# A change to a kernel

A Trainium2 kernel in raw Bass. Each change is traced through the code before it is run; then its result is given, and at the end why.

## The inputs

From the reference program:

~~~python
D_MODEL = 1024
BATCH = 1
SEQ = 512
DEPTH = 2
GLA_HEADS = 4
GLA_DK = 64
GLA_DV = 128
GLA_GATE_RANK = 16
GLA_GATE_TEMP = 16.0
GLA_CHUNK = 64
NSA_HEADS = 8
NSA_KV_GROUPS = 2
NSA_HPG = NSA_HEADS // NSA_KV_GROUPS
NSA_DH = 64
NSA_CMP_BLOCK = 32
NSA_CMP_STRIDE = 16
NSA_CMP_HIDDEN = 128
NSA_SEL_BLOCK = 64
NSA_TOPN = 16
NSA_WINDOW = 512
NSA_QBLOCK = 128
NSA_BRANCHES = 3
SGU_WIDTH = 2 * D_MODEL
SGU_GROUPS = 8
SGU_CHUNK = 128
FFN_HIDDEN = 4 * D_MODEL
NORM_EPS = 1e-6
NEG_BIG = -1e30
POS_BIG = 1e30
EVEN_PROJ_SIZES = (GLA_HEADS * GLA_DK, GLA_HEADS * GLA_DK, GLA_HEADS * GLA_DV, GLA_GATE_RANK, GLA_HEADS * GLA_DV, NSA_HEADS * NSA_DH, NSA_KV_GROUPS * NSA_DH, NSA_KV_GROUPS * NSA_DH, NSA_KV_GROUPS * NSA_DH, NSA_KV_GROUPS * NSA_DH, NSA_KV_GROUPS * NSA_DH, NSA_KV_GROUPS * NSA_DH, NSA_HEADS * NSA_BRANCHES)
EVEN_PROJ_WIDTH = sum(EVEN_PROJ_SIZES)
EVEN_MIX_WIDTH = GLA_HEADS * GLA_DV + NSA_HEADS * NSA_DH
DEPTH_2 = 1
HEAD_DIM = 64
N_HEADS_B = 4
def setup_inputs(seed=0):
    out = dict(first_inputs(seed))
    for name, value in second_inputs(seed + 1).items():
        if name != "x":
            out[name + "_2"] = value
    return out
def setup_inputs(seed=0):
    import zlib
    import numpy as np
    out = dict(_drawn_inputs(seed))
    spreads = {}
    factors = {'nsa_gate_b': 4.701,
     'o_ln_g': 3.8,
     'o_ln_b': 8.0,
     'b_ada_2': 6.216,
     'norm_mix_2': 8.0,
     'norm_ffn_2': 8.0,
     'norm_final_2': 2.781}
    for name, (base, spread) in spreads.items():
        noise = np.random.default_rng([zlib.crc32(name.encode()), seed]).standard_normal(out[name].shape)
        drawn = base * np.exp(spread * noise) if base else spread * noise
        out[name] = jnp.asarray(drawn.astype(out[name].dtype))
    for name, factor in factors.items():
        out[name] = (out[name] * factor).astype(out[name].dtype)
    return out
~~~

## The kernel

This version passes the check below. Parts that the changes do not touch are left out, as marked.

~~~python
from contextlib import ExitStack
import numpy as np
import concourse.bass as bass
from concourse import mybir
F32 = mybir.dt.float32
F32R = mybir.dt.float32r
I32 = mybir.dt.int32
ALU = mybir.AluOpType
ACT = mybir.ActivationFunctionType
AX = mybir.AxisListType
P = 128
SEQ, D = 512, 1024
# ... lines 13 to 34 left out
    def link(self, instruction):
        instruction.then_inc(self.semaphore, 1)
        self.n = self.n + 1
        self.engine.wait_ge(self.semaphore, self.n)
    def enter(self, it, links):
        self.base, self.links = self.n, links
# ... lines 41 to 43 left out
class Stage:
    def __init__(self, first, count, unit, done, per):
        self.first, self.count, self.unit, self.done, self.per = first, count, unit, done, per
E_IN = ("small", "gq", "gk", "gv0", "kc", "gv1", "nq0", "nq1", "ks_kw", "vs_vw", "gr0", "gr1")
def plan():
    order = [("e_in", len(E_IN), 2), ("e_out", 4, 0),
             ("f0_up0", 6, 2), ("f0_down0", 6, 0), ("f0_up1", 6, 2), ("f0_down1", 6, 0),
             ("f0_up2", 4, 2), ("f0_down2", 4, 0),
             ("o_u0", 2, 2), ("o_v", 8, 2), ("o_u", 6, 2), ("o_out", 8, 0),
             ("f1_up0", 6, 2), ("f1_down0", 6, 0), ("f1_up1", 6, 2), ("f1_down1", 6, 0),
             ("f1_up2", 4, 2), ("f1_down2", 4, 0),
             ("s_qk", 6, 2), ("s_va", 3, 2), ("s_small", 1, 1), ("s_qkb", 2, 2), ("s_vb", 1, 2),
             ("s_gate", 8, 2), ("s_upa", 1, 8), ("s_upb", 1, 8), ("s_out", 4, 0),
             ("g_up0", 12, 2), ("g_down0", 6, 0), ("g_up1", 10, 2), ("g_down1", 5, 0)]
    stages, n, u, done = {}, 0, 0, 0
    for name, count, units in order:
        stages[name] = Stage(n, count, u, done, units or 1)
        n += count
        u += count * units
        done += count * units if units else count + 3
    return stages, n, u
def program(nc, A, out):
    S, N_TILES, N_UNITS = plan()
    TWO_PIECES = tuple(E_IN.index(name) for name in ("small", "ks_kw", "vs_vw"))
    ctx = ExitStack()
    def loaded(n):
        return 16 * (n // 2 + 1) + 16 * sum(t <= n and t % 2 == n % 2 for t in TWO_PIECES)
    def tiles(eng, stage, body):
        pairs = stage.count // 2
        if pairs > 1:
            with eng.Fori(0, pairs) as it:
                body(it * 2, 0, it)
                body(it * 2 + 1, 1, it)
        elif pairs:
            body(0, 0, 0)
            body(1, 1, 0)
        if stage.count % 2:
            body(stage.count - 1, 0, pairs)
    with ctx:
        def sb(name, shape, dt=F32):
            return ctx.enter_context(nc.sbuf_tensor(name, shape, dt))
        KB_ = 256
        arena = [0]
        def place(name, shape, at_kb, dt=F32):
            stack = ExitStack()
            if at_kb:
                arena[0] += 1
                stack.enter_context(nc.sbuf_tensor(f"pad{arena[0]}", [P, int(at_kb * KB_)], F32))
            t = stack.enter_context(nc.sbuf_tensor(name, shape, dt))
            stack.close()
            return t
        h = sb("h", [P, NT, D])
        w_raw = sb("w_raw", [P, 2, TILE])
        w_hi = sb("w_hi", [P, 2, TILE], F32R)
        w_lo = sb("w_lo", [P, 2, TILE], F32R)
        key_parts = place("key_parts", [P, 4, SEQ], 0, F32R)
        g1_row = sb("g1_row", [P, D])
# ... lines 101 to 106 stand in the diff
        col_mod = sb("col_mod", [P, 4, DK])
        small = sb("small", [P, 64])
        ss = sb("ss", [P, 16])
        rstd = sb("rstd", [P, 16])
        root = sb("root", [P, 17])
        neg_half = sb("neg_half", [P, 1])
        att_stat = sb("att_stat", [P, 2, 16])
        chunk_decay = sb("chunk_decay", [P, 2, 8])
        branch_gate = sb("branch_gate", [P, NT, NG_COLS])
        col_gain = cols[:, 0:48].rearrange("p (g k) -> p g k", g=6)
        c_col = cols[:, 48:56]
        b_ada_col = cols[:, 56:104]
        ln_g_col = cols[:, 104:120]
        ln_b_col = cols[:, 120:136]
        b_gate = cols[:, 136:138]
        gla_norm = cols[:, 138:142]
        cmp_pos = cols[:, 142:174].rearrange("p (x a) -> p x a", x=2)
        b_forget = sb("b_forget", [4, 1])
        f_pick = sb("f_pick", [P, 4], F32R)
        key_part_f = place("key_part_f", [P, SEQ], 0, F32R)
        f_row = sb("f_row", [P, SEQ])
        W_, M_, R_, E_, X_, Y_ = 0, 4, 20, 24, 34, 66
        work = place("work", [P, 2, SEQ], W_)
        const_rows = place("const_rows", [P, 3, P], W_)
        m = place("m", [P, NT, D], M_)
        row_gain = place("row_gain", [P, D], R_)
        x_hi = place("x_hi", [P, DK, SEQ], X_, F32R)
        x_lo = place("x_lo", [P, DK, SEQ], X_ + 16, F32R)
# ... lines 135 to 140 stand in the diff
        nq_s = place("nq_s", [P, 8, SEQ], Y_ + 16, F32R)
        key_parts_y = place("key_parts_y", [P, 2, SEQ], Y_ + 32, F32R)
        x_c = place("x_c", [P, 4, SEQ], Y_ + 36)
        o_gla = place("o_gla", [P, 4, SEQ], Y_ + 36)
        g_v = place("g_v", [P, NT, 512], Y_ + 44)
        v_sw = place("v_sw", [P, NT, 4, HD], Y_ + 52)
        k_end = place("k_end", [P, 2, SEQ], Y_ + 56.25)
        k_end_t = place("k_end_t", [P, 2, P], Y_ + 60.25)
        gla_mask = place("gla_mask", [P, P], Y_ + 61.25)
        key_part_k = place("key_part_k", [P, SEQ], Y_ + 60.25, F32R)
        cmp_one = place("cmp_one", [P, NT, 32], Y_ + 61.75)
        cmp_hid = place("cmp_hid", [P, 4, 32], Y_ + 62.25)
        k_cmp = place("k_cmp", [P, 2, 32], Y_ + 62.75)
        cmp_add = place("cmp_add", [P, NT, 32], Y_ + 63)
        cmp_x = [place("cmp_x_k", [P, 2, 8, 2, CMP_N], W_), place("cmp_x_v", [P, 2, 8, 2, CMP_N], M_)]
        cmp_rows = place("cmp_rows", [P, P], M_ + 4)
        v_cmp = place("v_cmp", [P, NT, 2, HD], W_)
        gn_sum = place("gn_sum", [P, SEQ], W_ + 2)
        key_hi = [[key_parts[:, 0, :], key_parts[:, 1, :]], [key_parts[:, 2, :], key_parts[:, 3, :]]]
        key_lo = [[key_parts_y[:, 0, :], key_parts_y[:, 1, :]], [key_part_f[:, :], key_part_k[:, :]]]
        cmp_w1 = [place("cmp_w1_k", [P, 16, P], E_), place("cmp_w1_v", [P, 16, P], Y_ + 8)]
        am = place("am", [P, 2, 2, P], E_ + 8)
        cum = place("cum", [P, 2, SEQ], M_)
        t1 = place("t1", [P, 2, SEQ], M_ + 4)
        state = place("state", [P, 2, 8, P], M_ + 8)
        gn_square = place("gn_square", [P, 4, SEQ], M_ + 8)
        cmp_p = place("cmp_p", [P, 8, NT, 32], M_)
        cmp_pt = place("cmp_pt", [P, 8, P], M_ + 4)
        w_gate = place("w_gate", [P, 256], R_)
        gate_rows = place("gate_rows", [P, NG_COLS], R_ + 1)
        cmp_w2 = place("cmp_w2", [P, 2, HD], R_ + 1.5)
        keep = place("keep", [P, SEQ], R_ + 2)
        n_causal = place("n_causal", [P, SEQ], R_ + 2)
        n_prob = place("n_prob", [P, 2, 2, SEQ], E_)
        n_prob_t = [place("n_prob_t0", [P, 2, SEQ], M_ + 8), place("n_prob_t1", [P, 2, SEQ], M_ + 12),
                    place("n_prob_t2", [P, 2, SEQ], Y_ + 56.25)]
        nsa_hi = place("nsa_hi", [P, 4, SEQ], Y_, F32R)
        nsa_lo = place("nsa_lo", [P, 4, SEQ], Y_ + 44, F32R)
        gla_hi = place("gla_hi", [P, 4, SEQ], X_, F32R)
        gla_lo = place("gla_lo", [P, 4, SEQ], X_ + 16, F32R)
        u_t = place("u_t", [P, 8, SEQ], M_)
        v_ln = place("v_ln", [P, NT, SGU], Y_ + 32)
        y_hi = place("y_hi", [P, 16, SEQ], Y_, F32R)
        y_lo = place("y_lo", [P, NT, SGU], Y_ + 32, F32R)
        w_s = place("w_s", [P, 8, P], E_)
        w_sum = place("w_sum", [P, 8, P], E_)
        w_st = place("w_st", [P, 8, P], E_ + 4)
        bn = place("bn", [P, NT, 4, 6], E_ + 8)
        mv = place("mv", [P, NT, 2], E_ + 8.75)
        b_s_row = place("b_s_row", [P, 8, P], R_)
        small_row = place("small_row", [P, P], E_ + 9)
        q_k = place("q_k", [P, 12, SEQ], Y_)
        gate_t = place("gate_t", [P, 2 * DK, SEQ], Y_)
        bias_near = place("bias_near", [P, SLOTS, 256], Y_ + 24)
        bias_far = place("bias_far", [P, 2, SLOTS, 224], Y_ + 28)
        q_kb = place("q_kb", [P, 4, SEQ], Y_ + 36)
        f_tmp = place("f_tmp", [P, SEQ], Y_ + 44)
        o_rows = place("o_rows", [P, 2, P], Y_ + 46)
# ... lines 199 to 207 left out
        col_no = place("col_no", [P, 260], Y_ + 48, I32)
# ... lines 209 to 217 left out
        ps = ctx.enter_context(nc.psum_tensor("ps", [P, 8, 512], F32))
# ... lines 219 to 253 left out
        f_made, f_sum, up_ready = sem("f_made"), sem("f_sum"), sem("up_ready")
# ... lines 255 to 261 left out
        ada_sum, ada_mm, ada_mod, c_ready = sem("ada_sum"), sem("ada_mm"), sem("ada_mod"), sem("c_ready")
# ... lines 263 to 308 left out
        ada_count = {(0, 0): 1, (1, 0): 2, (2, 0): 3, (2, 1): 4, (3, 0): 5, (4, 0): 6, (5, 0): 7, (5, 1): 8}
# ... lines 310 to 453 left out
            n = S["s_small"].first
            load(n, n % 2, [(by8(w_raw, n % 2)[:, :, 0:P], w_s2[:, :, FZ:FZ + P])])
            load_listed("s_qkb", w_s2, [QB, KB])
            load_listed("s_vb", w_s2, [VB])
            load_cols("s_gate", w_s2, GZA)
            load_rows("s_upa", w_ua, 0)
            load_rows("s_upb", w_ub, 0)
            load_rows("s_out", w_out2, 0)
            load_pairs("g_up0", w_g1, 0)
            row(A["norm_final_2"])
            load_rows("g_down0", w_g2, 0)
            load_pairs("g_up1", w_g1, 12)
            load_rows("g_down1", w_g2, 12)
            ends = [(t, slice(0, D)) for t in range(3)] + [(3, slice(0, D // 2)), (3, slice(D // 2, D))]
            for i, (t, cols) in enumerate(ends):
                sp.wait_ge(final_done, 5 if t == 3 else i + 1)
                sp.dma_start(out[0].rearrange("(t p) d -> p t d", p=P)[:, t, cols], m[:, t, cols]).then_inc(stored, 16)
            sp.wait_ge(stored, 16 * len(ends))
        @block.gpsimd
        def _(pool):
            chain = Chain(pool, pool_chain)
            nc.gpsimd.memset(ident[:, :], 0.0).then_inc(pool_chain, 1)
            nc.gpsimd.memset(causal[:, :], 0.0).then_inc(pool_chain, 1)
            nc.gpsimd.memset(gla_mask[:, :], 1.0).then_inc(pool_chain, 1)
            nc.gpsimd.memset(keep[:, :], 1.0).then_inc(pool_chain, 1)
            nc.gpsimd.memset(cmp_add[:, :, :], 0.0).then_inc(pool_chain, 1)
            nc.gpsimd.memset(cmp_one[:, :, :], 1.0).then_inc(pool_chain, 1)
            chain.n = 6
            chain.link(nc.gpsimd.memset(neg_half[:, :], -0.5))
            chain.link(nc.gpsimd.affine_select(out=ident[:, :], in_=ident[:, :], compare_op=ALU.not_equal, fill=1.0,
                                               base=0, pattern=[[-1, P]], channel_multiplier=1))
            chain.link(nc.gpsimd.affine_select(out=causal[:, :], in_=causal[:, :], compare_op=ALU.is_ge, fill=NEG,
                                               base=0, pattern=[[-1, P]], channel_multiplier=1))
            nc.gpsimd.memset(small[:, 22:23], EPS)
            nc.gpsimd.memset(ones[:, :], 1.0).then_inc(consts_made, 1)
            chain.link(nc.gpsimd.affine_select(out=gla_mask[:, :], in_=gla_mask[:, :], compare_op=ALU.is_ge, fill=0.0,
                                               base=0, pattern=[[1, P]], channel_multiplier=-1))
            chain.link(nc.gpsimd.affine_select(out=gla_mask[:, CH:P], in_=gla_mask[:, CH:P], compare_op=ALU.is_ge,
                                               fill=0.0, base=-CH, pattern=[[0, CH]], channel_multiplier=1))
            nc.gpsimd.memset(am[:, :, :, :], 0.0)
            nc.gpsimd.memset(cmp_hid[:, :, :], 0.0)
            nc.gpsimd.memset(small[:, 21:22], 4.0 * EPS)
            pool.wait_ge(w_hi_ready, 1)
            used = [by8(w_, 0)[:, :, P:2 * P] for w_ in (w_lo, w_raw, w_hi)]
            nc.gpsimd.tensor_tensor(used[0], used[1], used[2].bitcast(F32), ALU.subtract).then_inc(w_lo_ready, 1)
            for t in range(NT):
                for tile_, fill in ((cmp_add, NEG), (cmp_one, 0.0)):
                    nc.gpsimd.affine_select(out=tile_[:, t, :], in_=tile_[:, t, :], compare_op=ALU.is_ge, fill=fill,
                                            base=P * t - (CMP_BLOCK - 1), pattern=[[-CMP_STRIDE, 32]],
                                            channel_multiplier=1)
            nc.gpsimd.memset(keep[:, 0:SEQ:CH], 0.0).then_inc(e_masks, 1)
            pool.wait_ge(cmp_mm, 1)
            nc.gpsimd.memset(v_cmp[:, :, :, :], 0.0).then_inc(e_masks, 1)
            for hd in range(GLA_HEADS):
                pool.wait_ge(bank_free, 4 + DENSE_E + hd + 1)
                pool.wait_ge(gn_done, hd + 1)
                nc.gpsimd.tensor_tensor(o_gla[:, hd, :], o_gla[:, hd, :], e_t[:, 4 + hd, :], ALU.mult).then_inc(gla_value, 1)
# ... lines 511 to 517 stand in the diff
                        .then_inc(ada_loaded[s], 16)
                    if k:
                        ada_use(cc, k - 1)
                ada_use(cc, DK - 1)
            def ada_use(cc, k):
                s = k % 2
                ada_n[s] += 16
                pool.wait_ge(ada_loaded[s], ada_n[s])
                if k == 0:
                    chain.link(nc.gpsimd.tensor_scalar(ada_acc[:, cc % 2, :], ada_w[:, s, :], c_col[:, k:k + 1], None, ALU.mult))
                    return
                chain.link(nc.gpsimd.tensor_scalar(ada_w[:, s, :], ada_w[:, s, :], c_col[:, k:k + 1], None, ALU.mult))
# ... lines 530 to 535 stand in the diff
                ada_chunk(cc)
            pool.wait_ge(ws_loaded, 16)
            for g in range(8):
                last_ = nc.gpsimd.affine_select(out=w_s[:, g, :], in_=w_s[:, g, :], compare_op=ALU.is_ge,
                                                fill=0.0, base=0, pattern=[[-1, P]], channel_multiplier=1)
            last_.then_inc(s_masks, 1)
            for t in range(NT):
                pool.wait_ge(ln_stat, t + 1)
                chain.link(nc.gpsimd.tensor_scalar(mv[:, t, 1:2], mv[:, t, 1:2], EPS, None, ALU.add))
                nc.gpsimd.tensor_tensor(mv[:, t, 1:2], mv[:, t, 1:2], neg_half[:, 0:1],
                                        ALU.pow).then_inc(ln_rstd, 1)
            pool.wait_ge(h2_ready, 2 + h2_base("f1_0") + 6)
            for cc in range(3, 6):
                ada_chunk(cc)
            nc.gpsimd.iota(col_no[:, 0:256], pattern=[[1, 256]], base=0, channel_multiplier=0).then_inc(f_made, 1)
            nc.gpsimd.iota(col_no[:, 256:257], pattern=[[0, 1]], base=0, channel_multiplier=1).then_inc(f_made, 1)
            for f in range(DK):
                pool.wait_ge(bank_free, 4 + S["s_upb"].unit + f + 1)
                nc.gpsimd.tensor_tensor(gate_of(f), gate_of(f), gate_of(DK + f),
                                        ALU.add).then_inc(y_value, 1)
        @block.scalar
        def _(act):
            chain = Chain(act, act_chain)
            def split_hi(n, slot, arrived, used):
                act.wait_ge(w_loaded[slot], arrived)
                if not isinstance(used, int) or used > 0:
                    act.wait_ge(mm_done, used)
                nc.scalar.activation(w_hi[:, slot, :], w_raw[:, slot, :], ACT.Copy).then_inc(w_hi_ready, 1)
            def split_next(st, i, q, it):
                n = st.first + q + 1
                if isinstance(i, int) and st.first + i + 1 >= N_TILES:
                    return
                if isinstance(i, int) and isinstance(it, int):
                    n = st.first + i + 1
                    split_hi(n, n % 2, loaded(n), i * st.per + st.done)
                else:
                    split_hi(i + (st.first + 1), n % 2, it * (loaded(n + 2) - loaded(n)) + loaded(n),
                             i * st.per + st.done)
            def unit_wait(st, i, f, per=2):
                act.wait_ge(mm_done, i * per + (st.done + f + 1))
            def bank(st, q, f):
                return (st.unit + 2 * q + f) % 4
            def take_up(name, body):
                st = S[name]
                def turn(i, q, it):
                    split_next(st, i, q, it)
                    for f in range(2):
                        unit_wait(st, i, f)
                        body(i, q, f, bank(st, q, f))
                tiles(act, st, turn)
            def splits(name):
                tiles(act, S[name], lambda i, q, it: split_next(S[name], i, q, it))
            def square_m(t, e, src, dst):
                c = e % 16
                return nc.scalar.activation(dst, src, ACT.Square, scale=1.0 / 32.0, accum_out=ss[:, c:c + 1])
            def root_of(t, e, src, dst):
                c = e % 16
                chain.link(square_m(t, e, src, dst))
                nc.scalar.activation(root[:, c:c + 1], ss[:, c:c + 1], ACT.Sqrt, bias=small[:, 22:23]).then_inc(squares, 1)
            def root_table():
                nc.scalar.activation(root[:, 16:17], small[:, 22:23], ACT.Sqrt)
            def bank_pair(t):
                return ps_flat[:, t * 1024:(t + 1) * 1024]
            def first_hi():
                for k in range(DK):
                    act.wait_ge(xt_done, k + 1)
                    nc.scalar.activation(x_hi[:, k, :], ps[:, k, :], ACT.Copy, scale=col_gain[:, 0, k:k + 1]).then_inc(x_hi_ready, 1)
            def turned_hi(p, a):
                for k in range(DK):
                    src, dst, gain = turned_piece(p, a, k), x_hi[:, k, 256 * a:256 * a + 256], col_gain[:, p, k:k + 1]
                    act.wait_ge(xt_done, x_base(p, a) + (3, 4, 3, 4, 7, 8, 7, 8)[k])
                    if k in (2, 3, 6, 7) or (k >= 2 and p >= 4):
                        act.wait_ge(x_ready, x_base(p, a) + k - 1)
                    if p >= 4 and k % 2:
# ... lines 610 to 1140 left out
        def _(dve):
            chain = Chain(dve, dve_chain)
            def split_lo(n, slot):
                dve.wait_ge(w_hi_ready, n + 1)
                nc.vector.tensor_tensor(w_lo[:, slot, :], w_raw[:, slot, :], w_hi[:, slot, :].bitcast(F32),
                                        ALU.subtract).then_inc(w_lo_ready, 1)
# ... lines 1147 to 1164 left out
            def first_lo():
                for k in range(DK):
                    dve.wait_ge(x_hi_ready, k + 1)
                    nc.vector.scalar_tensor_tensor(x_lo[:, k, :], ps[:, k, :], col_gain[:, 0, k:k + 1],
                                                   x_hi[:, k, :].bitcast(F32), ALU.mult, ALU.subtract).then_inc(x_ready, 1)
            def turned_lo(p, a):
                for k in range(DK):
                    hi, dst = x_hi[:, k, 256 * a:256 * a + 256], x_lo[:, k, 256 * a:256 * a + 256]
                    dve.wait_ge(x_hi_ready, x_base(p, a) + k + 1)
                    if p >= 4 and k % 2:
                        rest = work[:, k // 2 % 2, 256:512]
                        chain.link(nc.vector.scalar_tensor_tensor(rest, turned_piece(p, a, k), col_gain[:, p, k:k + 1],
                                                                  hi.bitcast(F32), ALU.mult, ALU.subtract))
                        o = nc.vector.tensor_scalar(dst, rest, col_bias[:, p - 4, k:k + 1], None, ALU.add)
                    elif p >= 4:
                        o = nc.vector.tensor_tensor(dst, work[:, k // 2 % 2, 0:256], hi.bitcast(F32), ALU.subtract)
                    else:
                        o = nc.vector.scalar_tensor_tensor(dst, turned_piece(p, a, k), col_gain[:, p, k:k + 1],
                                                           hi.bitcast(F32), ALU.mult, ALU.subtract)
                    o.then_inc(x_ready, 1)
            def head_split_lo(p, i):
                n = S[HEADS[p]].first + i
                dve.wait_ge(w_hi_ready, n + 1)
                nc.vector.tensor_tensor(head_lo[p, i][:, :], w_raw[:, n % 2, :], head_hi[p, i][:, :].bitcast(F32),
                                        ALU.subtract).then_inc(w_lo_ready, 1)
            def split_counted(n):
                dve.wait_ge(w_lo_ready, n)
                split_lo(n, n % 2)
            def splits_halved(name, first=0):
                st = S[name]
                for i in range(first, st.count - 1):
                    split_next(st, i, i)
            def post(pass_no, e, partial, row_no, p):
                n = S[HEADS[p]].first
                dve.wait_ge(rows_loaded, 16 * row_no)
                def gained(t):
                    dve.wait_ge(squares, e + 2 * (t // 2) + t + 1)
                    chain.link(nc.vector.tensor_tensor(m[:, t, :], m[:, t, :] if partial and t < 2 else bank_pair(t),
                                                       row_gain[:, :], ALU.mult))
                def joined(t):
                    q = e + 2 * (t // 2) + t
                    rooted(q)
                    nc.vector.scalar_tensor_tensor(h[:, t, :], m[:, t, :], rstd[:, q % 16:q % 16 + 1], h[:, t, :],
                                                   ALU.mult, ALU.add).then_inc(h_ready, 1)
                head_split_lo(p, 0)
                for t in (0, 1):
                    if partial:
                        add_sum(pass_no, t)
                    if t == 0:
                        gained(0)
                joined(0)
                gained(1)
                joined(1)
                normed(0, e + 2)
                normed(1, e + 3)
                head_split_lo(p, 1)
                turned_lo(p, 0)
                for t in (2, 3):
                    gained(t)
                    joined(t)
                normed(2, e + 6)
                normed(3, e + 7)
                turned_lo(p, 1)
                dve.wait_ge(w_lo_ready, n + 2)
                split_lo(n + 2, n % 2)
            def add_sum(pass_no, t):
                dve.wait_ge(mm_done, sum_done(pass_no, t))
                nc.vector.tensor_tensor(m[:, t, :], m[:, t, :], bank_pair(t), ALU.add).then_inc(m_added, 1)
            nc.vector.memset(small[:, 16:17], 0.0).then_inc(h2_ready, 2)
            nc.vector.memset(small[:, 17:18], 0.0).then_inc(gate_used, 2)
            def square_x(t):
                dve.wait_ge(x_loaded[t], 16)
                nc.vector.tensor_tensor_reduce(out=m[:, t, :], in0=h[:, t, :], in1=h[:, t, :], scale=1.0 / D, scalar=0.0,
# ... lines 1238 to 1243 stand in the diff
            square_x(3)
            normed(2, 2)
            normed(3, 3)
            first_lo()
            for which, (first, count) in ((1, (32, 88)), (2, (120, 54))):
                dve.wait_ge(consts_turned, which + 1)
                nc.vector.tensor_copy(cols[:, first:first + count], ps[:, 2 + which, 0:count]).then_inc(consts_taken, 1)
            split_counted(1)
            def gate_sums():
                dve.wait_ge(e_masks, 1)
                for b_ in range(2):
                    dve.wait_ge(gla_pre, b_ + 1)
                    chain.link(nc.vector.tensor_scalar(cum[:, b_, :], cum[:, b_, :], 0.0, None, ALU.min))
                    chain.link(nc.vector.tensor_tensor(cum[:, b_, :], cum[:, b_, :], t1[:, b_, :], ALU.subtract))
                    chain.link(nc.vector.tensor_scalar(cum[:, b_, :], cum[:, b_, :], 1.0 / 16.0, None, ALU.mult))
                    chain.link(nc.vector.tensor_tensor_scan(cum[:, b_, :], keep[:, :], cum[:, b_, :], 0.0,
                                                            ALU.mult, ALU.add))
                    c3 = cum[:, b_, :].rearrange("p (n c) -> p n c", c=CH)
                    nc.vector.tensor_tensor(k_end[:, b_, :].rearrange("p (n c) -> p n c", c=CH),
                                            c3[:, :, CH - 1:CH].broadcast_to([P, 8, CH]), c3,
                                            ALU.subtract).then_inc(gla_log, 1)
            def decayed():
                dve.wait_ge(bank_free, 4 + 6)
                for b_ in range(2):
                    dve.wait_ge(gla_exp, b_ + 1)
                    nc.vector.tensor_tensor(e_t[:, b_, :], e_t[:, b_, :], t1[:, b_, :], ALU.mult)
                    chain.link(nc.vector.tensor_tensor(k_end[:, b_, :], k_end[:, b_, :], e_t[:, 2 + b_, :], ALU.mult))
                    nc.vector.tensor_tensor(e_t[:, 2 + b_, :], e_t[:, 2 + b_, :], cum[:, b_, :], ALU.mult).then_inc(gla_ops, 1)
            def cmp_blocks(step):
                x, part = divmod(step, 2)
                for g in range(2):
                    src = x_c[:, 2 * x + g, :].rearrange("p (c s) -> p s c", s=CMP_STRIDE)
                    o = nc.vector.tensor_tensor(
                        cmp_x[x][:, part, :, g, :], src[:, 0:CMP_STRIDE:2, part:part + CMP_N],
                        cmp_pos[:, x, 8 * part:8 * part + 8].unsqueeze(2).broadcast_to([P, 8, CMP_N]), ALU.add)
                o.then_inc(cmp_x_ready, 1)
            def keep_causal(v):
                dve.wait_ge(gla_a, v + 1)
                if v >= 2:
                    dve.wait_ge(gla_o, v - 1)
                for j in range(2):
                    o = nc.vector.copy_predicated(am[:, v % 2, j, :], gla_mask[:, :].bitcast(I32),
                                                  ps[:, 3 + j, 0:P])
                o.then_inc(gla_am, 1)
            def next_states(v):
                b_, t = divmod(v, 4)
                dve.wait_ge(gla_ds, v + 1)
                for c in range(2 if t < 3 else 1):
                    n = 2 * t + c
                    chain.link(nc.vector.scalar_tensor_tensor(
                        state[:, b_, n + 1, :], state[:, b_, n, :], chunk_decay[:, b_, n:n + 1],
                        ps[:, 3 + c, 2 * P:3 * P], ALU.mult, ALU.add))
                dve.sem_inc(gla_s, 1)
            def cmp_max(w):
                stat = small[:, 32 + 16 * w:48 + 16 * w]
                part = cmp_p[:, 4 * w:4 * w + 4, :, :]
                dve.wait_ge(cmp_scored, w + 1)
                add = nc.vector.tensor_tensor(
                    part, ps[:, 7, :].rearrange("p (t h c) -> p h t c", h=4, t=NT),
                    cmp_add[:, :, :].unsqueeze(1).broadcast_to([P, 4, NT, 32]), ALU.add)
# ... lines 1304 to 1307 left out
                nc.vector.tensor_tensor(flat, flat, stat.unsqueeze(2).broadcast_to([P, 16, 32]),
                                        ALU.subtract).then_inc(cmp_less, 1)
            def cmp_scale(w):
# ... lines 1311 to 1314 left out
                chain.link(nc.vector.tensor_tensor(part, part, cmp_one[:, :, :].unsqueeze(1).broadcast_to([P, 4, NT, 32]),
# ... lines 1316 to 1323 left out
                nc.vector.tensor_tensor(flat, flat, stat.unsqueeze(2).broadcast_to([P, 16, 32]),
# ... lines 1325 to 1329 left out
            def heads_low(x):
                bank_ = x % 3
                for z in range(2):
# ... lines 1333 to 1335 left out
                    o = nc.vector.scalar_tensor_tensor(nq_s[other, hd, :], ps[r, bank_, :], HD ** -0.5,
                                                       nq_s[r, hd, :].bitcast(F32), ALU.mult, ALU.subtract)
                o.then_inc(bank_free, 1)
            def keys_low(x):
                bank_, f = x % 3, x - 16
                for g in range(2):
                    r, other = slice(g * HD, (g + 1) * HD), slice((1 - g) * HD, (2 - g) * HD)
                    dve.wait_ge(heads_hi, 8 + 4 * f + 2 * g + 2)
                    for dst in (r, other):
                        o = nc.vector.tensor_tensor(key_lo[f][g][dst, :], ps[r, bank_, :],
                                                    key_hi[f][g][r, :].bitcast(F32), ALU.subtract)
                o.then_inc(bank_free, 1)
            def in_between(x):
                if x == 2:
                    gate_sums()
                if x == 3:
                    dve.wait_ge(e_loaded, 16 * 3)
                    dve.wait_ge(bank_free, 4 + 3)
                    nc.vector.tensor_tensor(branch_gate[:, :, :], branch_gate[:, :, :],
                                            gate_rows[:, :].unsqueeze(1).broadcast_to([P, NT, NG_COLS]),
# ... lines 1356 to 1415 left out
            def n_take(pair):
# ... lines 1417 to 1421 left out
                nc.vector.tensor_tensor(lo, src, hi.bitcast(F32), ALU.subtract).then_inc(n_taken, 1)
# ... lines 1423 to 1429 left out
            def gla_part(hd):
                dve.wait_ge(gla_hi_ready, hd + 1)
                nc.vector.tensor_tensor(gla_lo[:, hd, :], o_gla[:, hd, :], gla_hi[:, hd, :].bitcast(F32),
                                        ALU.subtract).then_inc(gla_ready, 1)
            def split_lo_part(n, part):
                dve.wait_ge(w_hi_ready, n + 1)
                c = slice(part * TILE // 2, (part + 1) * TILE // 2)
                o = nc.vector.tensor_tensor(w_lo[:, n % 2, c], w_raw[:, n % 2, c], w_hi[:, n % 2, c].bitcast(F32), ALU.subtract)
# ... lines 1438 to 1466 left out
            def two_parts(hi, lo, src):
                chain.link(nc.vector.tensor_copy(hi, src))
                return nc.vector.tensor_tensor(lo, src, hi.bitcast(F32), ALU.subtract)
# ... lines 1470 to 1485 left out
            def ada_take(cc, half, b_):
                dve.wait_ge(ada_mm, ada_count[cc, half])
                if cc in (2, 5):
                    row_, cols_ = g1_row if cc == 2 else g2_row, slice(half * 512, half * 512 + 512)
# ... lines 1490 to 1492 left out
            def ada_columns(cc, b_):
                j = ada_column[cc]
                dve.wait_ge(ada_turned, j + 1)
                chain.link(nc.vector.tensor_tensor(
                    col_mod[:, j, :].rearrange("p (c h) -> p c h", h=2),
                    ps[:, b_, 0:256].rearrange("p (h c x) -> p c h x", h=2, x=32)[:, :, :, 0],
                    b_ada_col[:, DK * cc:DK * cc + DK].rearrange("p (c h) -> p c h", h=2), ALU.add))
# ... lines 1500 to 1527 left out
            def y_part(f):
                dve.wait_ge(y_hi_ready, f + 1)
                nc.vector.tensor_tensor(y_lo[:, :, f * P:(f + 1) * P], work[:, f % 2, :].rearrange("p (n c) -> p n c", c=P),
                                        y_hi[:, f, :].bitcast(F32).rearrange("p (n c) -> p n c", c=P),
                                        ALU.subtract).then_inc(y_ready, 1)
            def gated(f):
# ... lines 1534 to 1540 left out
                nc.vector.scalar_tensor_tensor(w4, ps[:, 4 + f % 4, :].rearrange("p (n c) -> p n c", c=P),
                                               ln_g_col[:, f:f + 1], r.unsqueeze(1).broadcast_to([P, NT, P]),
# ... lines 1543 to 1551 left out
            for i in range(st.count):
                split_next(st, i, i)
                if i == 0:
# ... lines 1555 to 1557 left out
                    for t in range(NT):
                        dve.wait_ge(ln_rstd, t + 1)
                        nc.vector.tensor_scalar(v_ln[:, t, :], v_ln[:, t, :], mv[:, t, 0:1], mv[:, t, 1:2],
                                                ALU.subtract, ALU.mult).then_inc(ln_done, 1)
# ... lines 1562 to 1639 left out
            def take_pair(pair):
# ... lines 1641 to 1651 left out
                nc.vector.tensor_tensor(lo, src, hi.bitcast(F32), ALU.subtract).then_inc(a_taken, 1)
# ... lines 1653 to 1656 left out
            def forget_sum():
# ... lines 1658 to 1660 left out
                chain.link(nc.vector.tensor_tensor(fb, fb, fa, ALU.subtract))
                chain.link(nc.vector.tensor_tensor_scan(fa, ones[0:4, 0:1].broadcast_to([4, SEQ]), fb, 0.0,
# ... lines 1663 to 1666 left out
                nc.vector.tensor_tensor(f_two[32:36, :], fa, f_two[0:4, :].bitcast(F32), ALU.subtract).then_inc(f_made, 1)
# ... lines 1668 to 1670 left out
            def forget_rest():
# ... lines 1672 to 1675 left out
                chain.link(nc.vector.tensor_tensor(lo[:, :, 0:4], by8(w_raw, n % 2)[:, :, 0:4], hi[:, :, 0:4].bitcast(F32),
                                                   ALU.subtract))
                nc.vector.tensor_copy(hi[:, :, 32:36], lo[:, :, 0:4].bitcast(F32)).then_inc(w_lo_ready, 1)
            def split_half(n, part):
# ... lines 1680 to 1682 left out
                o = nc.vector.tensor_tensor(w_lo[:, n % 2, c], w_raw[:, n % 2, c], w_hi[:, n % 2, c].bitcast(F32), ALU.subtract)
# ... lines 1684 to 1737 left out
            def mg_part(f):
                dve.wait_ge(y_hi_ready, 16 + f + 1)
                nc.vector.tensor_tensor(mg_lo[:, f, :], gate_of(f), mg_hi[:, f, :].bitcast(F32),
                                        ALU.subtract).then_inc(mg_ready, 1)
# ... lines 1742 to 1831 left out
        def _(pe):
# ... lines 1833 to 1836 left out
            def warm(count):
                for _ in range(count):
                    nc.tensor.matmul(ps[:, 7, 3 * P:4 * P], ones[:, :], ident[:, :], start=True, stop=True)
# ... lines 1840 to 2169 left out
            def gn_sums():
                pe.wait_ge(gn_sq, 1)
                for hd in range(GLA_HEADS):
                    o = nc.tensor.matmul(ps[32 * hd:32 * hd + 32, 4, :], ones[:, 0:32], gn_square[:, hd, :], start=True, stop=True)
                o.then_inc(gn_mm, 1)
            def gn_spreads():
                pe.wait_ge(gn_rs, 1)
                for hd in range(GLA_HEADS):
                    r = slice(32 * hd, 32 * hd + 32)
                    nc.tensor.matmul(ps[:, 3 + hd, :], ident[r, 32 * hd:32 * hd + 1].broadcast_to([32, P]), gn_sum[r, :],
# ... lines 2180 to 2254 left out
            def fill_r(x, k):
                i, f = divmod(x, 2)
                if k == 0:
                    pe.wait_ge(w_lo_ready, i + 1)
                    pe.wait_ge(cmp_kept, 2)
                    if x > DENSE_E:
                        pe.wait_ge(bank_free, 4 + x)
                hi, lo, blk = by8(w_hi, i % 2), by8(w_lo, i % 2), slice(f * P, (f + 1) * P)
                o = mm3(ps[:, 7, :], hi[:, k, blk], lo[:, k, blk], x_hi[:, k, :], x_lo[:, k, :], k == 0, k == DK - 1)
                if k == DK - 1:
                    o.then_inc(mm_done, 1)
            for k in range(2):
                fill_r(DENSE_E, k)
            n_scores(0)
            n_scores(1)
            for k in range(2, DK):
                fill_r(DENSE_E, k)
            def e_part(i, t):
                st = S["e_out"]
                pe.wait_ge(w_lo_ready, st.first + i + 1)
                s, toks = (st.first + i) % 2, slice(t * P, (t + 1) * P)
                hi, lo = by2(w_hi, s), by2(w_lo, s)
                src_hi, src_lo = (gla_hi, gla_lo) if E_OUT[i] < 2 else (nsa_hi, nsa_lo)
                for half in range(2):
                    for kk in range(2):
                        k, cols_ = (2 * E_OUT[i] + kk) % 4, slice(half * 512, half * 512 + 512)
                        o = mm3(ps[:, 2 * t + half, :], src_hi[:, k, toks], src_lo[:, k, toks], hi[:, kk, cols_], lo[:, kk, cols_],
                                i == 0 and kk == 0, i == 3 and kk == 1)
                return o
            for u in range(N_N):
                if u + 2 < N_N:
                    n_scores(u + 2)
                if u >= 3 and u % 2:
                    n_values((u - 3) // 2, 0)
                    n_values((u - 3) // 2, 1)
                n_turn(u, 0)
                n_turn(u, 1)
                for x, k in r_during(u):
                    fill_r(x, k)
            pe.wait_ge(n_taken, N_N // 4)
            pe.wait_ge(n_exped, 2 * (N_N - 1))
            pe.wait_ge(w_lo_ready, S["e_out"].first + 1)
            e_part(0, 0)
            n_values(N_N // 2 - 1, 0)
            n_values(N_N // 2 - 1, 1)
            e_part(0, 1)
            pe.wait_ge(n_taken, N_N // 2)
            pe.wait_ge(bank_free, 4 + 2 * len(E_IN))
            e_part(0, 2)
            e_part(0, 3).then_inc(mm_done, 1)
            pe.wait_ge(gla_ready, 4)
            for t in range(NT):
                o = e_part(1, t)
            o.then_inc(mm_done, 1)
            tail("e_out", e_part, 1)
            def ada(st, i, cc, half):
                b_ = ada_bank(st, i)
# ... lines 2312 to 2319 stand in the diff
                                             ada_acc[:, cc % 2, c * 256:(c + 1) * 256], start=True, stop=True)
                o.then_inc(ada_mm, 1)
            def ada_turn(st, i, cc):
                b_ = ada_bank(st, i)
                pe.wait_ge(bank_free, st.unit + 2 * i + 4)
                pe.wait_ge(ada_rows, ada_count[cc, 0])
                for half in range(2):
                    o = nc.tensor.transpose(ps[:, b_, half * P:(half + 1) * P], ada_r[:, half * P:(half + 1) * P], ident[:, :])
                o.then_inc(ada_turned, 1)
            def mlp_layer(l, first_pass, frees):
                for part in range(3):
                    sums, turns = ada_sum_at.get((l, part), {}), ada_turn_at.get((l, part), {})
                    st = S[f"f{l}_up{part}"]
                    def bank_read(i, f, sums=sums, turns=turns):
                        if f == 0 and i - 1 in sums:
                            pe.wait_ge(ada_rows, ada_count[sums[i - 1]])
                        if f == 0 and i - 1 in turns:
                            pe.wait_ge(ada_mod, ada_column[turns[i - 1]] + 1)
                    if part:
                        pe.wait_ge(acc_free, frees + 2 * part)
                    if part == 0:
                        head(1 if l == 0 else 3)
                    for i in range(0 if part else 2, st.count):
                        turned_tile(st, i, None, None, bank_read)
                        if i in turns:
                            ada_turn(st, i, turns[i])
                        if i in sums:
                            ada(st, i, *sums[i])
                    summed(f"f{l}_down{part}", first_pass + part, h2_hi, h2_lo, h2_ready, 2 + h2_base(f"f{l}_{part}"),
                           before=2 + 2 * l, ada_last=ada_count[sums[st.count - 1]] if st.count - 1 in sums else None)
            mlp_layer(0, 1, 0)
            def mixed(f):
                if f == 0:
                    pe.wait_ge(ln_done, 4)
                    pe.wait_ge(ws_copied, 4)
                if f >= 4:
                    pe.wait_ge(mix_evac, f - 3)
                for t in range(NT):
                    o = nc.tensor.matmul(ps[:, 4 + f % 4, t * P:(t + 1) * P], v_ln[:, t, f * P:(f + 1) * P],
                                         w_st[:, f // 2, :], start=True, stop=True)
                o.then_inc(mix_mm, 1)
            def after_unit(i, f):
                for y in mixed_after.get(4 + 2 * i + f, ()):
                    mixed(y)
            head(2)
            st = S["o_v"]
            for i in range(st.count):
                wide_tile(st, i)
                if i == 1:
                    pe.wait_ge(x_ready, x_base(3, 0))
                    pe.wait_ge(s_masks, 1)
                    for g in range(8):
                        o = nc.tensor.transpose(ps[:, 4 + g // 4, (g % 4) * P:(g % 4 + 1) * P], w_s[:, g, :], ident[:, :])
                        if g % 4 == 3:
                            o.then_inc(ws_mm, 1)
                if i == 3:
                    for half in range(2):
                        pe.wait_ge(ws_copied, half + 1)
                        nc.tensor.matmul(ps[:, 6 + half, :], ones[:, :],
# ... lines 2379 to 2412 left out
            def s_scores(u):
# ... lines 2414 to 2420 left out
                if not dil_:
                    n, hd = P * (t + 1), 2 * it + half
                    nc.tensor.matmul(ps[:, s, 0:n], q_kb[r, it, toks], q_kb[r, 2 + it, 0:n], start=True, stop=False)
                    nc.tensor.matmul(ps[:, s, 0:n], f_pick[:, hd:hd + 1].broadcast_to([P, P]), f_two[:, 0:n],
# ... lines 2425 to 2527 left out
            def pair_scores(pair):
# ... lines 2529 to 2533 left out
                if not dil_:
# ... lines 2535 to 2537 left out
                    for s, r in heads:
                        nc.tensor.matmul(ps[:, s, 0:n], f_pick[:, 2 * it + s:2 * it + s + 1].broadcast_to([P, P]),
# ... lines 2540 to 2611 left out
~~~

## The check

Each version is built for the chip and then run in the instruction-level simulator with its race detector on. The run must end, and the outputs must be finite and agree with the reference within bounds. A version can fail by a data race, a semaphore race, a deadlock, NaN or inf, wrong values, a read of memory that it has not written, or a refusal by the build. The simulator fills memory that was never written with NaN and refuses most reads of bytes that still belong to an earlier tile.

## Change 1, to the kernel above

~~~diff
--- before.py
+++ after.py
@@ -101,6 +101,7 @@
         g2_row = sb("g2_row", [P, D])
         ident = sb("ident", [P, P])
         ones = sb("ones", [P, P])
+        ones_r = sb("ones_r", [P, 8], F32R)
         causal = sb("causal", [P, P])
         cols = sb("cols", [P, 174])
         col_bias = sb("col_bias", [P, 2, DK])
@@ -135,6 +136,7 @@
         h2_hi = place("h2_hi", [P, 12, SEQ], Y_, F32R)
         h2_lo = place("h2_lo", [P, 12, SEQ], Y_ + 24, F32R)
         ada_w = place("ada_w", [P, 2, 1024], Y_ + 48)
+        ada_parts = place("ada_parts", [P, 2, 1024], Y_ + 48, F32R)
         ada_acc = place("ada_acc", [P, 2, 1024], E_)
         ada_r = place("ada_r", [P, 256], E_ + 8)
         e_t = place("e_t", [P, 8, SEQ], Y_)
@@ -511,7 +513,7 @@
             ada_n = [0, 0]
             def ada_chunk(cc):
                 if cc >= 2:
-                    pool.wait_ge(ada_mm, ada_count[cc - 2, 1 if cc - 2 in (2, 5) else 0])
+                    pool.wait_ge(ada_mm, ada_count[(2, 1) if cc == 3 else (cc - 2, 1 if cc == 4 else 0)])
                 for k in range(DK):
                     s = k % 2
                     pool.dma_start(ada_w[:, s, :], A["w_ada_2"][0, k * P:(k + 1) * P, cc * 1024:(cc + 1) * 1024])\
@@ -530,6 +532,10 @@
                 add = nc.gpsimd.tensor_tensor(ada_acc[:, cc % 2, :], ada_acc[:, cc % 2, :], ada_w[:, s, :], ALU.add)
                 chain.link(add)
                 if k == DK - 1:
+                    if cc in (2, 5):
+                        chain.link(nc.gpsimd.tensor_copy(ada_parts[:, 0, :], ada_acc[:, cc % 2, :]))
+                        chain.link(nc.gpsimd.tensor_tensor(ada_parts[:, 1, :], ada_acc[:, cc % 2, :],
+                                                           ada_parts[:, 0, :].bitcast(F32), ALU.subtract))
                     pool.sem_inc(ada_sum, 1)
             pool.wait_ge(c_ready, 1)
             for cc in range(3):
@@ -1238,6 +1244,7 @@
                                                op0=ALU.mult, op1=ALU.add, accum_out=ss[:, t:t + 1]).then_inc(x_squares, 1)
             square_x(1)
             dve.wait_ge(consts_turned, 1)
+            nc.vector.tensor_copy(ones_r[:, :], ones[:, 0:8])
             nc.vector.tensor_copy(cols[:, 0:32], ps[:, 0, 0:32]).then_inc(consts_taken, 1)
             normed(0, 0)
             normed(1, 1)
@@ -2312,8 +2319,9 @@
                 pe.wait_ge(bank_free, st.unit + 2 * i + 4)
                 pe.wait_ge(ada_sum, cc + 1)
                 if cc in (2, 5):
-                    o = nc.tensor.matmul(ps[:, b_, :], ones[:, :], ada_acc[:, cc % 2, half * 512:(half + 1) * 512],
-                                         start=True, stop=True)
+                    for z in range(2):
+                        o = nc.tensor.matmul(ps[:, b_, :], ones_r[:, 0:1].broadcast_to([P, P]), ada_parts[:, z, half * 512:(half + 1) * 512],
+                                             start=(z == 0), stop=(z == 1))
                 else:
                     for c in range(4):
                         o = nc.tensor.matmul(ps[32 * c:32 * c + 32, b_, 0:256], ones[:, 0:32],
~~~

### Trace

1. The diff in order.
 - `ones_r`: new `[P, 8]` F32R buffer, 32 bytes per partition.
 - `ada_parts`: `[P, 2, 1024]` F32R placed at `Y_ + 48`, the same 8 KiB as `ada_w`.
 - `ada_chunk`: the wait on `ada_mm` for cc = 3 goes from `ada_count[1, 0]` to `ada_count[2, 1]`.
 - `ada_use`: for cc 2 and 5, two Pool instructions at k = 7 write `ada_parts` slots 0 and 1 from `ada_acc`, before `sem_inc(ada_sum, 1)`.
 - Vector: a copy `ones` to `ones_r` after the wait on `consts_turned`.
 - PE `ada`: for cc 2 and 5, one fp32 matmul becomes two F32R matmuls into bank `b_`, reading `ones_r` and `ada_parts` in place of `ones` and `ada_acc`.

2. `ones_r`. Who writes it before PE reads it? Vector does, by `nc.vector.tensor_copy(ones_r[:, :], ones[:, 0:8])`. It follows `dve.wait_ge(consts_turned, 1)`. `ones` is set by Pool with `.then_inc(consts_made, 1)`. The PE wait on `consts_made` that would link the two is in left-out lines, so that link is not shown. The next Vector instruction increments `consts_taken`. The Trainium skill's PSUM page calls the VectorE queue strict FIFO. PE first reads `ones_r` in the up-projection phase, far later and after many Vector products. No fault is shown here.

3. Operand legality. `ones_r[:, 0:1].broadcast_to([P, P])` has step 0 along the free dimension, and its partitions come from dim 0. The kernel's `f_pick[:, hd:hd + 1].broadcast_to([P, P])` has the same form and dtype. The moving operand is 512 columns into one bank, which fits 512 fp32. Both operands are F32R and every writer writes the F32R-typed view. Pool touches SBUF only. The operands are legal.

4. The accumulation. z = 0 has start true and stop false; z = 1 has start false and stop true. Both are adjacent on PE, into the same bank and columns, with no other group between them. The second adds to the first. `o` is the z = 1 matmul, so `ada_mm` rises once per call, as before. The counts 1 to 8 in `ada_count` still hold. The sum of hi and lo over partitions is the old column sum. The values are right if `ada_parts` is intact.

5. Writing `ada_parts` over `ada_w`. At cc = 2, k = 6 uses slot 0 and k = 7 uses slot 1. Is either still needed when the parts are written? Each use is wrapped in `chain.link`, which waits for completion. The last reader, `add`, is linked as well. No DMA is outstanding: k = 7 was waited for with `pool.wait_ge(ada_loaded[s], ada_n[s])`, and the next load belongs to the next chunk. The first part is linked before the subtract reads it, and the subtract is linked before `pool.sem_inc(ada_sum, 1)`. PE's `pe.wait_ge(ada_sum, cc + 1)` therefore sees both parts complete.

6. The reload after cc = 2. Chunk 3's first DMA writes `ada_w[:, 0, :]`, now the bytes of `ada_parts`. The wait is now `ada_count[2, 1]` = 4, met only after both halves of cc = 2. Chunk 4 also waits for 4; chunk 5 waits for `ada_count[3, 0]` = 5. Chunk 2 waits for 1. Can the larger wait at chunk 3 deadlock? The matmuls for counts 3 and 4 need `ada_sum` of 3, which Pool has already given. In count order they precede count 5, the first that needs chunk 3. No cycle shows in the printed lines.

7. Other tenants of `Y_ + 48` to `Y_ + 56` between cc = 2 and cc = 3. `h2_lo` is 24 KiB from `Y_ + 24`, so it ends at `Y_ + 48`. `v_ln` and `y_lo` begin at `Y_ + 32`; with width 2048 they take 32 KiB and cover these bytes. Could `v_ln` be written while PE still reads cc = 2's parts? The tables `ada_sum_at` are left out. However, `w_s` at `E_` covers slot 0 of `ada_acc`, the source for cc = 2 in the earlier code. PE transposes `w_s` during `o_v`, so those reads belong to the layer before. `v_ln` takes results of later PE work, and matmuls complete in program order by the skill's TensorE page. This suspicion closes.

8. Tenants after cc = 5. The printed placement is `col_no = place("col_no", [P, 260], Y_ + 48, I32)`, 1040 bytes from the same start. Columns 0 to 255 are exactly `ada_parts[:, 0, 0:256]`, and column 256 is `ada_parts[:, 0, 256]`.

 Pool's code after the loop over cc 3, 4, 5 is `nc.gpsimd.iota(col_no[:, 0:256], ...)` and `nc.gpsimd.iota(col_no[:, 256:257], ...)`. What stands between the last write of `ada_parts` and these? Only `pool.sem_inc(ada_sum, 1)`. There is no wait on `ada_mm`.

9. The run at cc = 5. On entry Pool waits for `ada_mm` of 5. It loads and sums eight slices, writes both parts, raises `ada_sum` to 6, then issues the iotas at once. PE's call for (5, 0) waits for `ada_sum` of 6, then reads `ada_parts[:, 0, 0:512]` in the z = 0 matmul, and finishes with `ada_mm` = 7. The iota writes 257 of those columns. It depends on nothing that PE does after 6. PE's read depends on nothing after `ada_sum`; `f_made` is not among its waits in `ada`. The read and the write are therefore unordered in both directions.

 Did this hazard exist earlier? Then PE read `ada_acc` at `E_`, and `ada_w` was private to Pool and its DMAs, already drained by the chain. The iota had nothing to wait for. Moving PE's operand into these bytes makes it a hazard.

10. Effect on values. If the iota lands first, the high parts of columns 0 to 256 of half 0 become integer bit patterns, tiny as floats. `g2_row` would lose most of its sum there. The detector meets the unordered pair itself, so wrong values are secondary. The (5, 1) call reads columns 512 to 1023, which `col_no` does not reach.

11. Weighing. The `ada_w` reload is guarded by the altered wait, and the arithmetic and operands hold. The unguarded write of `col_no` over `ada_parts` of chunk 5 is certain from printed lines, with no order on any schedule. The forecast is a race report between Pool's iota and PE's matmul read at `Y_ + 48`.

Verdict before the run: it fails with a data race (chance of passing: 4 in 100).

### Result

The version failed with a data race.

~~~text
RaceCondition: Single-core race (core 0)
READ(ada_parts) without proper synchronization with prior op WRITE(col_no) which is Pool instruction #195, but this READ is only synchronized with Pool instructions through #194.
Prior Instruction I-1184 :  PL Iota out=[dt.int32@col_no_set:[[260, 128], [1, 256]]] pattern=[[1, 256]] base=0 channel_multiplier=0  update:S[f_made]++1
Current Instruction I-13146 :  PE Matmult wait:S[ada_sum]>=6 out=[dt.float32@ps_set+1536:[[4096, 128], [1, 512]]] in=[dt.float32r@ada_parts_set:[[2048, 128], [1, 512]], dt.float32r@ones_r_set:[[8, 128], [0, 128]]] start_tensor_calc=True stop_tensor_calc=False tile_size=(128, 128) tile_position=(0, 0) 
~~~

## Trying a fix

Steps 8 and 9 found this fault: Pool #195 is the first iota, writing `col_no`, while PE's `ada_parts` read waits only for `ada_sum` of 6, reached at #194. Pool needs an `ada_mm` wait; 8 also protects half 1 from later tenants gated by `f_made`.

~~~diff
--- before.py
+++ after.py
@@ -554,4 +554,5 @@
             for cc in range(3, 6):
                 ada_chunk(cc)
+            pool.wait_ge(ada_mm, ada_count[5, 1])
             nc.gpsimd.iota(col_no[:, 0:256], pattern=[[1, 256]], base=0, channel_multiplier=0).then_inc(f_made, 1)
             nc.gpsimd.iota(col_no[:, 256:257], pattern=[[0, 1]], base=0, channel_multiplier=1).then_inc(f_made, 1)
~~~

The wait for `ada_mm` of 8 puts both iotas after every PE read of chunk 5's parts, and `f_made` passes that order on. No count changes. The new risk is a deadlock, if a left-out consumer waits for `f_made` before the (5, 1) sum can run; `bias_near` overlaps `h2_lo`, so consumers likely come later. A race of a left-out tenant or a precision miss could still show. Chance of passing: 86 in 100.

The patched version passed the check.

The run confirms that the wait closes the race and meets no deadlock or wrong value; the patched version was not run on a chip. It cures the fault and keeps the whole change. A count of 7 would order both printed iotas; 8 gives up their overlap with the half 1 sum as well. The later tenants behind `f_made` and their place are guesses at left-out lines, which the run did not test alone.

## Why change 1 failed

The rule is that a write over bytes that another engine still has to read must be ordered after the completion of that read, directly or through other waits; the reader's wait for its producer does not give that order. It follows from the engines being unsynchronised. Before the change PE read `ada_acc` at `E_`, and Pool had waited for its own uses and DMAs of `ada_w`.

A chip could give wrong values too (not run): the Trainium skill's overview calls unsynchronised access to one memory by two engines a real hazard.

The trace in hindsight. The deciding step is 9, built on the overlap in step 8. Step 8 says that between the last write and the iotas stands "Only `pool.sem_inc(ada_sum, 1)`", but `chain.link` first issues a wait on Pool's own chain; that does not order the iotas after PE's read. Step 2 leaves the order of `ones` open on left-out lines, and step 7 infers the place of the chunk 2 reads without the left-out tables. The run of the patched version met no fault at either place. The lost values of step 10 would come from the same fault, and the added wait removes their cause.

To carry over. When an operand that another engine reads moves into other bytes, list every later tenant of those bytes and check that its writes are ordered after the reader's completion, directly or through other waits, not only that the reader waits for the producer.
